# A change to a kernel

A Trainium2 kernel in raw Bass for eight cores. Each change is traced through the code before it is run; then its result is given, and at the end why.

## The inputs

From the reference program:

~~~python
D_MODEL = 1024
BATCH = 8
SEQ = 2048
DEPTH = 1
DEC_BATCH = 128
DEC_SEQ = 4
PAST_LEN = 16384
PAGE_SIZE = 128
N_META = 16
MIX_W = D_MODEL
POOL_W = MIX_W // 2
CONV_W = MIX_W - POOL_W
POOL_WINDOWS = (2, 4, 8, 16)
N_POOL_GROUPS = len(POOL_WINDOWS)
POOL_GC = POOL_W // N_POOL_GROUPS
POOL_BUF = max(POOL_WINDOWS) - 1
CONV_K = 3
D_FF = 2816
EPS = 1e-6
kernel_name = "hybrid_pool_shortconv_convffn_step"
def setup_inputs(seed: int = 0) -> dict:
    key = jax.random.key(seed)
    ks = jax.random.split(key, 20)
    n = jax.random.normal
    f32 = jnp.float32
    return {
        "x_prompt": n(ks[0], (BATCH, SEQ, D_MODEL), f32),
        "x_sample": n(ks[1], (DEC_BATCH, DEC_SEQ, D_MODEL), f32),
        "state_pool": n(ks[2], (DEPTH, DEC_BATCH, POOL_BUF, POOL_W), f32),
        "state_conv": n(ks[3], (DEPTH, DEC_BATCH, CONV_K - 1, CONV_W), f32),
        "state_ffn": n(ks[4], (DEPTH, DEC_BATCH, CONV_K - 1, 2 * D_FF), f32),
        "meta_tokens": n(ks[5], (N_META, D_MODEL), f32),
        "norm_mix": 1.0 + 0.05 * n(ks[6], (DEPTH, D_MODEL), f32),
        "w_in": n(ks[7], (DEPTH, D_MODEL, POOL_W + 3 * CONV_W), f32) * D_MODEL ** -0.5,
        "w_pool": n(ks[8], (DEPTH, N_POOL_GROUPS, POOL_GC, POOL_GC), f32) * POOL_GC ** -0.5,
        "pool_scale": 1.0 + 0.1 * n(ks[9], (DEPTH, POOL_W), f32),
        "conv_w": n(ks[10], (DEPTH, CONV_K, CONV_W), f32) * CONV_K ** -0.5,
        "w_out": n(ks[11], (DEPTH, MIX_W, D_MODEL), f32) * MIX_W ** -0.5,
        "norm_ffn": 1.0 + 0.05 * n(ks[12], (DEPTH, D_MODEL), f32),
        "w_up": n(ks[13], (DEPTH, D_MODEL, 2 * D_FF), f32) * D_MODEL ** -0.5,
        "ffn_conv_w": n(ks[14], (DEPTH, CONV_K, 2 * D_FF), f32) * CONV_K ** -0.5,
        "ffn_conv_b": 0.02 * n(ks[15], (DEPTH, 2 * D_FF), f32),
        "w_down": n(ks[16], (DEPTH, D_FF, D_MODEL), f32) * D_FF ** -0.5,
        "norm_final": 1.0 + 0.05 * n(ks[17], (D_MODEL,), f32),
    }
~~~

## The kernel

This version passes the check below. Parts that the changes do not touch are left out, as marked.

~~~python
from contextlib import ExitStack
import numpy as np
import concourse.bass as bass
import concourse.mybir as mybir
from concourse.bass_utils import run_bass_kernel_spmd
F32 = mybir.dt.float32
BF16 = mybir.dt.bfloat16
AF = mybir.ActivationFunctionType
ALU = mybir.AluOpType
D = 1024
NCORES = 8
SEQ = 2048
NMETA = 16
NSEQ = 16
DSEQ = 4
NPAD = 4
SOFF = NMETA + NPAD
NSM = SOFF + NSEQ * DSEQ
NQ = NSM // 4
DFF = 2816
NFF = 22
EPS = 1e-6
NST = 4
TW = 512
WINDOWS = (2, 4, 8, 16)
NSLOT = 8 + NFF
# ... lines 27 to 29 left out
NW = 4
NX = 5
C_G1, C_G2, C_PS, C_CW, C_FW, C_FB, NCST = 0, 8, 16, 20, 32, 164, 208
# ... lines 33 to 36 left out
    def __init__(self, eng, fn, deps, dsem, idx):
        self.eng = eng
        self.fn = fn
        self.deps = deps
        self.dsem = dsem
        self.idx = idx
        self.pos = None
        self.sig = None
        self.signal = False
class Prog:
    def __init__(self):
        self.ops = []
        self.last_writer = {}
        self.readers = {}
    def op(self, eng, fn, reads=(), writes=(), dsem=None):
# ... lines 52 to 69 left out
    def emit(self, nc, final_wait_ops=()):
# ... lines 71 to 98 left out
        with ExitStack() as es:
# ... lines 100 to 103 left out
            def run_stream(ename, eng):
                waited = {}
                for o in streams[ename]:
                    need = {}
                    for d in o.deps:
# ... lines 109 to 111 left out
                        if p.dsem is None and p.eng == o.eng and (o.eng == "pe" or o.pos - p.pos > SAME_ENG_DIST):
# ... lines 113 to 121 left out
                    if o.sig is not None:
                        ins.then_inc(sems[o.sig[0]], 16 if o.dsem is not None else 1)
# ... lines 124 to 144 left out
def build_nc():
    nc = bass.Bass("TRN2", target_bir_lowering=False)
    def din(name, shape):
        return nc.dram_tensor(name, shape, F32, kind="ExternalInput").ap()
    def dout(name, shape):
        return nc.dram_tensor(name, shape, F32, kind="ExternalOutput").ap()
    xp = din("xp", [SEQ, D])
# ... lines 152 to 155 left out
    w_pool = din("w_pool", [128, 512])
    cst = din("cst", [128, NCST])
# ... lines 158 to 169 left out
    P = Prog()
    finals = []
    with ExitStack() as es:
# ... lines 173 to 176 left out
        wslot = [sb(f"wslot{i}", [128, 8, 256], BF16)[:] for i in range(NW)]
        w_out_sb = sb("w_out_sb", [128, 8, D], BF16)
        w_down_sb = sb("w_down_sb", [128, NFF, D], BF16)
# ... lines 180 to 187 left out
        xrot = [sb(f"xrot{i}", [128, D]) for i in range(2)]
        hbuf = [sb(f"hbuf{i}", [128, D], BF16) for i in range(3)]
        hT = sb("hT", [128, 8, TW], BF16)
        aT = sb("aT", [128, 8, TW], BF16)
        actT = sb("actT", [128, NFF, TW], BF16)
# ... lines 193 to 195 left out
        def sm(shape, keys, dt=F32):
# ... lines 197 to 223 left out
        Um = [sm([31], [("Um", i), "zeros"]) for i in range(2)]
        Um.append(gfin_sb[:, 974:1005])
        Am = [[sm([31], [("smscr", 0)]) for i in range(2)], [gfin_sb[:, 608 + i * 31:639 + i * 31] for i in range(2)]]
        GCs = sm([NSM], ["GCs"])
        Xcv = [sm([NQ, 6], [("XcvN", i), ("XcvH", i), "zeros"]) for i in range(2)]
        Tcs = [sm([NQ, 4], [("Tcs", i)]) for i in range(2)]
        hTs = sm([8, NSM], ["hTs"], BF16)
        aTs = sm([8, NSM], [("aTs", k) for k in range(8)], BF16)
# ... lines 232 to 238 left out
        rs_all = sb("rs_all", [128, 64])
        Usave = sb("Usave", [128, 4, 15])
# ... lines 241 to 252 left out
        U = [carve(527) for _ in range(2)]
        AB = [carve(527) for _ in range(2)]
        GC = [carve(512)]
        CV = [carve(514) for _ in range(2)]
        TT = [carve(512) for _ in range(2)]
        assert off <= ARENA
# ... lines 259 to 265 stand in the diff
        TRF = [TR[i][:].rearrange("p a b -> p (a b)").bitcast(F32) for i in range(2)]
        NG = len(G)
        gctr = [0]
        trctr = [0]
# ... lines 270 to 272 left out
        def galloc(nref=1):
            assert gfree, "out of PSUM banks (program-order allocation)"
            i = gfree.pop(0)
            gref[i] = nref
            return i
        def gdone(i):
            gref[i] -= 1
            assert gref[i] >= 0
            if gref[i] == 0:
                gfree.append(i)
        def gk(g):
            return ("G", g)
        def gt(g):
            return ("Gt", g)
        def sub(g, k):
            return G[g][:, k * NSM:(k + 1) * NSM]
        S1T = ["arS1_dve", "arS1_pe", "arS1_pool"]
        S3T = ["arS3_act", "arS3_pool"]
        def cc(col):
            return cst_sb[:, col:col + 1]
        wslot += [sm_arena[:, r * D:(r + 1) * D].bitcast(BF16).rearrange("p (a b) -> p a b", b=256) for r in range(1, 8)]
        alias_keys = {NW + r - 1: sm_keys(r * D, (r + 1) * D) for r in range(1, 8)}
        alias_keys_x = sm_keys(0, D)
        x1 = [x1b[:, i, :] for i in range(4)] + [sm_arena[:, 0:D]]
        x1_first = [True]
        def xr_of(s, i):
            return (4 * s + i) % NX
        def load_x1(s, i):
            r = xr_of(s, i)
            r0 = (s * 4 + i) * 128
            extra = []
            if r == NX - 1 and x1_first[0]:
                x1_first[0] = False
                extra = alias_keys_x
            P.op("sp", lambda e: e.dma_start(out=x1[r], in_=xp[r0:r0 + 128, :]),
                 writes=[("x1", r)] + extra, dsem=f"D_x1_{r}")
        load_x1(0, 0)
        P.op("sp", lambda e: e.dma_start(out=cst_sb[:], in_=cst[:, :]), writes=["cst"], dsem="D_cst")
# ... lines 311 to 321 stand in the diff
        def load_gfin():
            P.op("sp", lambda e: e.dma_start(out=gfin_sb[:], in_=gfin[:, :]), writes=["gfin", ("smscr", 1), ("Um", 2), ("UsN", 2), ("UsH", 2)], dsem="D_gfin")
# ... lines 324 to 336 left out
        def mk_ident():
            t = gfin_sb[:, 0:128]
            P.op("pool", lambda e: e.memset(t, 0.0), writes=["gfin"])
# ... lines 340 to 346 stand in the diff
        for q in range(4):
            res_dma(w_out_sb[:, 2 * q:2 * q + 2, :].rearrange("p a b -> p (a b)"),
                    w_out[:, q * 2 * D:(q + 1) * 2 * D], [("wo", 2 * q), ("wo", 2 * q + 1)], f"D_wout{q}")
# ... lines 350 to 357 stand in the diff
            plan.append(("w", wi))
            plan += [("r", r) for r in RES_AFTER.get(wi, ())]
        assert [i for k, i in plan if k == "r"] == list(range(len(resident)))
        plan.reverse()
        free_slots = list(range(NW))
        slot_of = {}
        alias_done = set()
        def pump(upto=None):
            while plan:
                kind, i = plan[-1]
                if upto is not None and kind == "w" and i >= upto:
                    return
                if kind == "r":
                    plan.pop()
                    dst, src, key, name = resident[i]
                    P.op("pool", lambda e, dst=dst, src=src: e.dma_start(out=dst, in_=src), writes=key, dsem=name)
                    continue
                if not free_slots:
                    return
                plan.pop()
                slot = free_slots.pop(0)
                slot_of[i] = slot
                extra = []
                if slot >= NW and slot not in alias_done:
                    alias_done.add(slot)
                    extra = alias_keys[slot]
                t = wplan[i]
                P.op("pool", lambda e, slot=slot, t=t: e.dma_start(
                    out=wslot[slot].rearrange("p a b -> p (a b)"), in_=w_str[t, :, :]),
                    reads=[("x1", W_AFTER_X[i])] if i in W_AFTER_X else [], writes=[("W", slot)] + extra, dsem=f"D_w{slot}")
        wuse = [0]
        def next_weights():
            wi = wuse[0]
            wuse[0] += 1
            return slot_of[wi]
        def release(slot):
            free_slots.append(slot)
            pump()
        def norm_stats(src, nrows, junk, junkkey, srckeys, power=False):
            n = nctr[0]
# ... lines 398 to 408 left out
            P.op("act", lambda e: e.activation(out=rs_all[0:nrows, n:n + 1], in_=ss_all[0:nrows, n:n + 1], func=AF.Sqrt,
                                               scale=1.0 / D, bias=epst[0:nrows, :]),
                 reads=[("ss", n), "epst"], writes=[("rs", n)])
            return n
        def norm_recip(n, nrows):
            P.op("dve", lambda e: e.reciprocal(out=rs_all[0:nrows, n:n + 1], in_=rs_all[0:nrows, n:n + 1]),
                 reads=[("rs", n)], writes=[("rs", n)])
        class Steps:
            def __init__(self, *fns):
                self.fns = list(fns)
            def step(self):
                self.fns.pop(0)()
# ... lines 421 to 430 stand in the diff
                         reads=list(srckeys) + [("rs", n)], writes=[hk])
# ... lines 432 to 453 left out
        def v3(ap, b=4):
            return ap.rearrange("p (a b) -> p a b", b=b)
# ... lines 456 to 462 left out
        def load_xrot(s, i):
# ... lines 464 to 477 stand in the diff
                    ins = e.matmul(out_ap, lhsT=wslot[slot][:, k, half * 128:(half + 1) * 128],
                                   rhs=rhsT[:, k, c0:c0 + ncols], start=(k == 0), stop=(k == nk - 1))
                return ins
            P.op("pe", f, reads=[("W", slot)] + rhs_keys, writes=[g] if isinstance(g, tuple) else [gk(g), gt(g)])
# ... lines 482 to 572 stand in the diff
                P.op("pool", lambda e: e.tensor_copy(out=us[:, :, 0:15], in_=stp_sb[:, j, :, :]),
# ... lines 574 to 578 left out
                si = 0
                while m < W:
                    lo = 15 - (W - 2 * m)
# ... lines 582 to 597 left out
                def comb_op():
                    P.op("dve", comb, reads=[("smscr", sc), ("Um", b), ("UsN", b), "invcnt"],
# ... lines 600 to 652 stand in the diff
                def hist(e):
# ... lines 654 to 664 left out
                P.op("dve", lambda e: e.scalar_tensor_tensor(out=t[:], in0=x[:, :, 2:6], scalar=cc(C_CW + 3 * j + 2),
# ... lines 666 to 692 stand in the diff
            for gi in range(0, nk, per):
                ks = korder[gi:gi + per]
                def f(e, ks=ks, gi=gi):
                    for n, k in enumerate(ks):
                        first = (gi + n == 0)
# ... lines 698 to 703 left out
        def resid(dst, nrows, dkey, ga, gb):
# ... lines 705 to 710 left out
            gdone(gb)
# ... lines 712 to 724 stand in the diff
                P.op("pe", lambda e, h=h: e.matmul(G[gab[h]][:, :], lhsT=w_pool_sb[:, g, :],
                                                   rhs=w_out_sb[:, g, h * 512:(h + 1) * 512], start=True, stop=True),
                     reads=[("wpool", g), ("wo", g)], writes=[gk(gab[h]), gt(gab[h])])
            P.op("act", lambda e: e.activation(out=w_out_sb[:, g, 0:512], in_=G[gab[0]][:, :], func=AF.Copy),
                 reads=[gk(gab[0])], writes=[("wo", g), gt(gab[0])])
            P.op("act", lambda e: e.activation(out=w_out_sb[:, g, 512:1024], in_=G[gab[1]][:, :], func=AF.Copy),
                 reads=[gk(gab[1])], writes=[("wo", g), gt(gab[1])])
            gdone(gab[0])
            gdone(gab[1])
        WDOWN_KEYS = [("wdown", q) for q in range(11)]
        def mm_part(lhsT_of_k, lkey_of_k, nrows, wsb, wkeys, ks, first, last, ga, gb):
            def f(e):
                for n, k in enumerate(ks):
                    st, sp = first and n == 0, last and n == len(ks) - 1
                    e.matmul(G[ga][0:nrows, :], lhsT=lhsT_of_k(k), rhs=wsb[:, k, 0:512], start=st, stop=sp)
# ... lines 740 to 747 stand in the diff
            r = xr_of(s, i)
            resid(x1[r], 128, ("x1", r), *gab)
            hb, hk = next_hb()
# ... lines 751 to 757 stand in the diff
            ks = S2_KORDER[:5]
            mm_part(lambda k: aTs[:, k, 0:NSM], lambda k: ("aTs", k), NSM, w_out_sb, WOUT_KEYS, ks, True, False, ga, gb)
            mid()
            ks = S2_KORDER[5:]
# ... lines 762 to 768 left out
        def stage3(s, hook=None):
            small = (s == 0)
# ... lines 771 to 839 left out
            for j in range(NFF):
# ... lines 841 to 855 left out
                if small and j == 1:
# ... lines 857 to 863 left out
                    gsm = small_mm(nslot)
# ... lines 865 to 867 left out
                gsm = None
                if j + 1 < NFF:
                    nslot = next_weights()
                    if small:
# ... lines 872 to 878 stand in the diff
            xi = j % 2
# ... lines 880 to 917 left out
        def final_norm_store(dst, nrows, dkey, junk, junkkey, out_ap, src_rows, dsem):
            n = norm_stats(dst[0:nrows, :], nrows, junk, junkkey, [dkey])
            def out():
# ... lines 921 to 925 left out
                finals.append(P.op("sp", lambda e: e.dma_start(out=out_ap, in_=dst[lo:hi, :]), reads=[dkey], dsem=dsem))
            return out
        def s4_mm(i, ks, first, last, gab):
            mm_part(lambda k: actT[:, k, i * 128:(i + 1) * 128], lambda k: ("actT", k, i), 128, w_down_sb, WDOWN_KEYS,
                    ks, first, last, *gab)
        def s4_post(s, i, gab):
            r = xr_of(s, i)
            resid(x1[r], 128, ("x1", r), *gab)
            r0 = (s * 4 + i) * 128
            hb, hk = next_hb(False)
            return final_norm_store(x1[r], 128, ("x1", r), hb[:, :], hk, yp[r0:r0 + 128, :], (0, 128), f"D_y_{r}")
        ALLK = list(range(NFF))
        def s4_block(s, i):
            gab = (galloc(), galloc())
            s4_mm(i, ALLK, True, True, gab)
            return lambda: s4_post(s, i, gab)
        def s4_last(s, i):
# ... lines 943 to 973 left out
            for h, eng in ((0, "sp"), (1, "act")):
# ... lines 975 to 979 left out
                finals.append(P.op(eng, lambda e, hs_=hs_: e.dma_start(out=yp[r0:r0 + 128, hs_], in_=x[:, hs_]),
                                   reads=[kk], dsem=f"D_yl{h}"))
        def s4_small():
            ga, gb = galloc(), galloc()
            mm_tok(lambda k: actTs[:, k, 0:NSM], lambda k: ("actTs", k), NSM, w_down_sb, WDOWN_KEYS, ALLK, 1, ga, gb)
            resid(xs_sb, NSM, "xs", ga, gb)
            return final_norm_store(xs_sb, NSM, "xs", hs[0:NSM, :], "hs", ys[:, :], (SOFF, NSM), "D_ys")
        def window(s):
# ... lines 988 to 1020 left out
            gab = (galloc(), galloc())
            s4_mm(3, ALLK[0:8], True, False, gab)
            n2[3].step()
            n2[2].step()
            s4_mm(3, ALLK[8:16], False, False, gab)
# ... lines 1026 to 1036 stand in the diff
            finals.append(P.op("sp", lambda e: e.dma_start(out=o_pool_p[:, :], in_=Usave[:].rearrange("p a b -> p (a b)")),
                               reads=[("Usave", j) for j in range(4)], dsem="D_o1"))
            finals.append(P.op("sp", lambda e: e.dma_start(out=o_conv_p[:, :], in_=CVsave[:].rearrange("p a b -> p (a b)")),
                               reads=[("CVsave", j) for j in range(4)], dsem="D_o2"))
            finals.append(P.op("sp", lambda e: e.dma_start(out=o_ffn_p[:, :], in_=OFp[:].rearrange("p a b -> p (a b)")),
                               reads=[("OFp", c) for c in range(44)], dsem="D_o3"))
# ... lines 1043 to 1052 left out
        def keep_busy(n):
            def f(e):
                for _ in range(n):
                    ins = e.matmul(G[5][:, 0:128], lhsT=ident[:], rhs=ident[:], start=True, stop=True)
                return ins
            P.op("pe", f, reads=["ident"], writes=[gk(5), gt(5)])
        keep_busy(48)
        nb = [norm1_block(0, 0), norm1_block(0, 1)]
        nb[0].step()
        nb[1].step()
        nb[0].step()
        keep_busy(8)
# ... lines 1065 to 1108 stand in the diff
            if j == 0:
                n2.append(s2_small_post(*gab_s))
# ... lines 1111 to 1128 stand in the diff
                for i in range(2):
                    s4_mm(i, ALLK[0:NFF - 3], True, False, gabs[i])
                for i in range(2):
                    for k in ALLK[NFF - 3:]:
                        s4_mm(i, [k], False, k == NFF - 1, gabs[i])
                    s4_post(s, i, gabs[i])()
# ... lines 1135 to 1143 stand in the diff
        P.emit(nc, final_wait_ops=finals)
    return nc
# ... lines 1146 to 1148 left out
def kernel(x_prompt, x_sample, state_pool, state_conv, state_ffn, meta_tokens,
# ... lines 1150 to 1155 left out
    cst = np.zeros((128, NCST), np.float32)
# ... lines 1157 to 1167 left out
    for i, pair in enumerate(S1_PAIRS_G):
        for h, (kind, j) in enumerate(pair):
# ... lines 1170 to 1212 left out
    return tuple(np.ascontiguousarray(o.astype(np.float32)) for o in outs)
~~~

## The check

Each version is built for the chip and then run in the instruction-level simulator with its race detector on. The run must end, and the outputs must be finite and agree with the reference within bounds. A version can fail by a data race, a semaphore race, a deadlock, NaN or inf, wrong values, a read of memory that it has not written, or a refusal by the build. The simulator fills memory that was never written with NaN and refuses most reads of bytes that still belong to an earlier tile. The race detector takes semaphore waits and drains, with what follows from them, as order. Queue order serves between TensorE's matmuls and transposes, except in the row-tile case below; on another engine it does not order a compute instruction's write after an earlier compute instruction's read, whatever the distance. It also counts as data races, when nothing orders them, two engines on one PSUM bank and 32-partition quadrant, reads included; two matmuls from different row tiles of one tiling mode into one bank and quadrant; and two Pool instructions in which different Q7 cores both read or both write the same 16 partitions, the cores being counted from each operand's start partition. A wait on an engine's compute instruction covers its earlier compute instructions. Most reads of SBUF or PSUM bytes last written under another tensor's name are refused, padding included.

## Change 1, to the kernel above

~~~diff
--- before.py
+++ after.py
@@ -259,7 +259,24 @@
         NT1P = 5
         T1p = [arena[:, i * 1028:(i + 1) * 1028].rearrange("p (h n) -> p h n", h=2) for i in range(NT1P)]
         assert NT1P * 1028 <= ARENA
-        wp_f32 = actT[:, 0:2, :].rearrange("p a b -> p (a b)").bitcast(F32)
+        wp_f32 = actT[:, 16:18, :].rearrange("p a b -> p (a b)").bitcast(F32)
+        def wd_f32(q0, q1):
+            return w_down_sb[:, 2 * q0:2 * q1, :].rearrange("p a b -> p (a b)").bitcast(F32)
+        xt1 = [wd_f32(5, 6), wd_f32(6, 7)]
+        scr = wd_f32(7, 11)
+        U2 = [scr[:, 0:527], scr[:, 527:1054]]
+        AB2 = [scr[:, 1054:1581], scr[:, 1581:2108]]
+        GC2 = [scr[:, 2108:2620]]
+        TT2 = [scr[:, 2620:3132], scr[:, 3132:3644]]
+        T1SET = dict(U=U2, AB=AB2, GC=GC2, TT=TT2, tag="2", wd=[("wdown", q) for q in range(7, 11)])
+        def hT_of(s):
+            if s < 2:
+                return actT[:, 8 * s:8 * s + 8, :], lambda i, s=s: [("actT", j, i) for j in range(8 * s, 8 * s + 8)]
+            return hT, lambda i: [("hT", i)]
+        def aT_of(s):
+            if s == 1:
+                return hT, lambda k, i: ("hT", i)
+            return aT, lambda k, i: ("aT", k, i)
         EsV = Esave[:].rearrange("p (h c) t -> p h c t", h=2)
         G = [psum(f"G{i}", [128, TW]) for i in range(6)]
         TR = [psum(f"TR{i}", [128, 8, 128], BF16) for i in range(2)]
@@ -311,11 +328,21 @@
         for i in range(1, 4):
             load_x1(0, i)
         P.op("sp", lambda e: e.dma_start(out=xs_sb[0:NSM, :], in_=xsm[:, :]), writes=["xs"], dsem="D_xs")
+        def t1_src(i):
+            if i < 2:
+                return xrot[i][:], [("xrot", i)]
+            return xt1[i - 2], [("wdown", 3 + i)]
+        def load_t1(i):
+            dst, keys = t1_src(i)
+            P.op("sp", lambda e: e.dma_start(out=dst, in_=xp[(4 + i) * 128:(5 + i) * 128, :]),
+                 reads=[("W", 1)], writes=keys, dsem=f"D_xt1_{i}")
         def load_states_s1():
+            for i in range(4):
+                load_t1(i)
             P.op("sp", lambda e: e.dma_start(out=stc_sb.rearrange("p a b c -> p (a b c)"), in_=st_conv[:, :]),
                  writes=[("stc", j) for j in range(4)], dsem="D_stc")
             P.op("sp", lambda e: e.dma_start(out=stp_sb.rearrange("p a b c -> p (a b c)"), in_=st_pool[:, :]),
-                 reads=[("W", 1)], writes=[("stp", j) for j in range(4)], dsem="D_stp")
+                 writes=[("stp", j) for j in range(4)], dsem="D_stp")
         def load_states_s3():
             P.op("sp", lambda e: e.dma_start(out=stf_sb.rearrange("p a b c -> p (a b c)"), in_=st_ffn[:, :]),
                  reads=[("aT", 5, 0)], writes=[("stf", c) for c in range(44)], dsem="D_stf")
@@ -340,7 +367,9 @@
             P.op("pool", lambda e: e.affine_select(out=t, in_=t, pattern=[[-1, 128]], compare_op=ALU.not_equal, fill=1.0,
                                                    base=0, channel_multiplier=1), reads=["gfin"], writes=["gfin"])
             P.op("pool", lambda e: e.tensor_copy(out=ident[:], in_=t), reads=["gfin"], writes=["ident"])
-        wplan = [t for _ in range(NST) for t in range(NSLOT)]
+        wplan = list(range(NSLOT)) + list(range(8, NSLOT))
+        for _ in range(NST - 2):
+            wplan += list(range(NSLOT))
         resident = []
         def res_dma(dst, src, key, name):
             resident.append((dst, src, key, name))
@@ -350,8 +379,8 @@
         for q in range(11):
             res_dma(w_down_sb[:, 2 * q:2 * q + 2, :].rearrange("p a b -> p (a b)"),
                     w_down[:, q * 2 * D:(q + 1) * 2 * D], [("wdown", q)], f"D_wdown{q}")
-        RES_AFTER = {3: (0, 1), 5: (2,), 7: (3,), 11: (4, 5, 6, 7, 8, 9, 10), 16: (11,), 20: (12,), 25: (13,),
-                     29: (14,)}
+        RES_AFTER = {3: (0, 1), 4: (2, 3), 5: (4,), 6: (5,), 7: (6, 7), 9: (8,), 13: (9,), 15: (10,), 17: (11,), 20: (12,),
+                     23: (13,), 26: (14,)}
         W_AFTER_X = {0: 0, 1: 2}
         plan = []
         for wi in range(len(wplan)):
@@ -421,10 +450,16 @@
             def __call__(self):
                 while self.fns:
                     self.step()
-        def norm_transpose(src, nrows, srckeys, hb, hk, dstT, col0, gcol, dstkeys, power=False):
+        def norm_transpose(src, nrows, srckeys, hb, hk, dstT, col0, gcol, dstkeys, power=False, act_scale=False):
             hbv = hb[0:nrows, :]
             n = norm_stats(src, nrows, hbv, hk, srckeys, power)
             def scale():
+                if act_scale:
+                    if not power:
+                        norm_recip(n, nrows)
+                    P.op("act", lambda e: e.activation(out=hbv, in_=src, func=AF.Copy, scale=rs_all[0:nrows, n:n + 1]),
+                         reads=list(srckeys) + [("rs", n)], writes=[hk])
+                    return
                 if power:
                     P.op("dve", lambda e: e.tensor_scalar(out=hbv, in0=src, scalar1=rs_all[0:nrows, n:n + 1],
                                                           scalar2=None, op0=ALU.mult),
@@ -464,14 +499,17 @@
             b = 4 * s + i
             P.op("sp", lambda e: e.dma_start(out=xrot[b % 2][:], in_=xp[b * 128:b * 128 + 128, :]),
                  writes=[("xrot", b % 2)], dsem=f"D_xrot{b % 2}")
-        def norm1_block(s, i, power=False):
+        def norm1_block(s, i, power=False, act_scale=False):
             if s == 0:
-                src, sk = x1[i], ("x1", i)
+                src, sk = x1[i], [("x1", i)]
+            elif s == 1:
+                src, sk = t1_src(i)
             else:
                 b = 4 * s + i
-                src, sk = xrot[b % 2][:], ("xrot", b % 2)
+                src, sk = xrot[b % 2][:], [("xrot", b % 2)]
             hb, hk = next_hb()
-            return norm_transpose(src, 128, [sk], hb, hk, hT, i * 128, C_G1, [("hT", i)], power)
+            dst, keys = hT_of(s)
+            return norm_transpose(src, 128, sk, hb, hk, dst, i * 128, C_G1, keys(i), power, act_scale)
         def mm_feat(slot, half, rhsT, rhs_keys, ncols, out_ap, g, nk=8, c0=0):
             def f(e):
                 for k in range(nk):
@@ -482,91 +520,97 @@
         S1_PAIRS = S1_PAIRS_G
         POST_RANK = {("u", False): 0, ("u", True): 0, ("gb", True): 1, ("v", True): 2, ("gc", True): 3, ("gc", False): 1,
                      ("gb", False): 2}
-        U_AT = ({3: (1, 1, 4), 2: (2, 2, 5), 1: (4, 4, 8), 0: (7, 7, 8)}, {3: (0,), 2: (1,), 1: (4,), 0: (7,)})
-        def stage1(s, mid=None):
-            small = (s == 0)
-            hkeys = [("hT", i) for i in range(4)]
-            slots = {}
-            hold = []
-            head = {}
-            if small:
-                for pi in range(2):
-                    head[pi] = (next_weights(), [galloc(), galloc()])
-                slot, gg = head[0]
-                for c0 in (0, 256):
-                    for half in range(2):
-                        mm_feat(slot, half, hT, [("hT", c0 // 128), ("hT", c0 // 128 + 1)], 256,
-                                G[gg[half]][:, c0:c0 + 256], gg[half], c0=c0)
-                mid()
-                slot, gg = head[1]
+        U_AT = ({3: (1, 1, 4), 2: (2, 2, 5), 1: (4, 4, 8), 0: (7, 7, 8)}, {3: (1,), 2: (2,), 1: (4,), 0: (8,)},
+                {3: (0,), 2: (1,), 1: (4,), 0: (7,)})
+        T0SET = dict(U=U, AB=AB, GC=GC, TT=TT, tag="", wd=[])
+        class Stage1:
+            def __init__(self, s):
+                self.s = s
+                self.small = (s == 0)
+                self.bs = T1SET if s == 1 else T0SET
+                self.src, keys = hT_of(s)
+                self.keys = keys
+                self.hkeys = [k for i in range(4) for k in keys(i)]
+                self.slots = {}
+                self.hold = []
+                self.banks = {}
+                self.pi = 0
+            def cols(self, pi, slot, c0, c1):
+                if pi not in self.banks:
+                    self.banks[pi] = [galloc(), galloc()]
+                gg = self.banks[pi]
+                ks = [k for i in range(c0 // 128, c1 // 128) for k in self.keys(i)]
                 for half in range(2):
-                    mm_feat(slot, half, hT, hkeys, TW, G[gg[half]][:, :], gg[half])
-            for pi, pair in enumerate(S1_PAIRS):
-                if pi in head:
-                    slot, gg = head[pi]
-                    gsm = galloc(2)
-                else:
-                    slot = next_weights()
-                    gsm = galloc(2) if small else None
-                if pi not in head:
-                    gg = [galloc(), galloc()]
-                    for half in range(2):
-                        mm_feat(slot, half, hT, hkeys, TW, G[gg[half]][:, :], gg[half])
+                    mm_feat(slot, half, self.src, ks, c1 - c0, G[gg[half]][:, c0:c1], gg[half], c0=c0)
+            def smalls(self, slot):
+                i = trctr[0] % 2
+                trctr[0] += 1
+                for half in range(2):
+                    mm_feat(slot, half, hTs, ["hTs"], NSM, TRF[i][:, half * NSM:(half + 1) * NSM], ("TR", i))
+                return i
+            def pair(self, slot, free):
+                s, small, bs, pi = self.s, self.small, self.bs, self.pi
+                self.pi += 1
+                pair = S1_PAIRS[pi]
+                if pi not in self.banks:
+                    self.cols(pi, slot, 0, TW)
+                gg = self.banks[pi]
+                gsm = self.smalls(slot) if small else None
                 for half, (kind, j) in enumerate(pair):
-                    slots[(kind, j)] = (gg[half], gsm, half)
-                if small:
-                    for half in range(2):
-                        mm_feat(slot, half, hTs, ["hTs"], NSM, sub(gsm, half), gsm)
-                release(slot)
+                    self.slots[(kind, j)] = (gg[half], gsm, half)
+                if free:
+                    release(slot)
                 for half, (kind, j) in sorted(enumerate(pair), key=lambda t: POST_RANK[t[1][0], "v" in (pair[0][0], pair[1][0])]):
-                    g = slots[(kind, j)][0]
+                    g = self.slots[(kind, j)][0]
                     if kind == "u":
-                        main_u_out(j, g)
+                        main_u_out(j, g, bs)
                         rest = small_u(j, gsm, half) if small else None
-                        fin_u = main_u(s, j, g)
-                        at = U_AT[min(s, 1)][j]
-                        hold.append((at[0], fin_u))
+                        fin_u = main_u(s, j, g, bs)
+                        at = U_AT[min(s, 2)][j]
+                        self.hold.append((at[0], fin_u))
                         if small:
                             cell = []
-                            hold.append((at[1], lambda rest=rest, cell=cell: cell.append(rest())))
-                            hold.append((at[2], lambda cell=cell: cell[0]()))
+                            self.hold.append((at[1], lambda rest=rest, cell=cell: cell.append(rest())))
+                            self.hold.append((at[2], lambda cell=cell: cell[0]()))
                     elif kind == "gc":
-                        gc_out(g, gsm if small else None, half)
+                        gc_out(g, gsm if small else None, half, bs)
                     elif kind == "v":
                         rest = small_cv(j, gsm, half) if small else None
-                        main_cv(s, j, g)
+                        main_cv(s, j, g, bs)
                         if rest is not None:
                             rest()
                     elif kind == "gb":
                         bj = j % 2
-                        P.op("dve", lambda e, g=g, j=j, bj=bj: e.tensor_tensor(
-                            out=aT[:, 4 + j, :], in0=G[g][:, :], in1=TT[bj], op=ALU.mult),
-                            reads=[gk(g), ("TT", bj)], writes=[("aT", 4 + j, i) for i in range(4)] + [gt(g), "arS1_dve"])
+                        dst, dk = aT_of(s)
+                        P.op("dve", lambda e, g=g, j=j, bj=bj, dst=dst: e.tensor_tensor(
+                            out=dst[:, 4 + j, :], in0=G[g][:, :], in1=bs["TT"][bj], op=ALU.mult),
+                            reads=[gk(g), ("TT" + bs["tag"], bj)] + bs["wd"],
+                            writes=[dk(4 + j, i) for i in range(4)] + [gt(g), "arS1_dve"])
                         gdone(g)
                         if small:
                             P.op("dve", lambda e, gsm=gsm, half=half, j=j, bj=bj: e.tensor_tensor(
-                                out=v3(aTs[:, 4 + j, :]), in0=v3(sub(gsm, half)), in1=Tcs[bj][:], op=ALU.mult),
-                                reads=[gk(gsm), ("Tcs", bj)], writes=[("aTs", 4 + j), gt(gsm)])
-                            gdone(gsm)
-                if small and pi == 1:
-                    scale_wpool()
-                if small and pi in (4, 5):
-                    fold(2 * pi - 8)
-                    fold(2 * pi - 7)
-                for fn in [f for (at, f) in hold if at == pi]:
+                                out=v3(aTs[:, 4 + j, :]), in0=v3(subT(gsm, half)), in1=Tcs[bj][:], op=ALU.mult),
+                                reads=[("TR", gsm), ("Tcs", bj)], writes=[("aTs", 4 + j)])
+                self.flush(pi)
+            def flush(self, pi):
+                for fn in [f for (at, f) in self.hold if at == pi]:
                     fn()
-            return [f for (at, f) in hold if at >= len(S1_PAIRS)]
+        def stage1(s):
+            st = Stage1(s)
+            for _ in S1_PAIRS:
+                st.pair(next_weights(), True)
+        def subT(i, half):
+            return TRF[i][:, half * NSM:(half + 1) * NSM]
         def small_u(j, gsm, half):
             W = WINDOWS[j]
             b = (0, 2, 1, 0)[j]
             sc = j % 2
             um, us = Um[b], Us[b]
-            sp_ap = sub(gsm, half)
+            sp_ap = subT(gsm, half)
             P.op("act", lambda e: e.activation(out=um[:, 15:31], in_=sp_ap[:, 0:16], func=AF.Copy),
-                 reads=[gk(gsm), "zeros"], writes=[("Um", b), gt(gsm)])
+                 reads=[("TR", gsm), "zeros"], writes=[("Um", b)])
             P.op("act", lambda e: e.activation(out=us[:, :, 15:19], in_=v3(sp_ap[:, SOFF:NSM]), func=AF.Copy),
-                 reads=[gk(gsm)], writes=[("UsN", b), gt(gsm)])
-            gdone(gsm)
+                 reads=[("TR", gsm)], writes=[("UsN", b)])
             P.op("act", lambda e: e.activation(out=Usave[:, j, :], in_=um[:, 16:31], func=AF.Copy),
                  reads=[("Um", b)], writes=[("Usave", j)])
             def rest():
@@ -600,53 +644,62 @@
                          writes=[("smscr", sc), ("aTs", j)])
                 return comb_op
             return rest
-        def main_u_out(j, g):
+        def main_u_out(j, g, bs):
             b = j % 2
-            u = U[b]
+            u, tag = bs["U"][b], bs["tag"]
             P.op("act", lambda e: e.activation(out=u[:, 15:527], in_=G[g][:, :], func=AF.Copy),
-                 reads=[gk(g)] + S3T, writes=[("UN", b), gt(g)])
+                 reads=[gk(g)] + S3T + bs["wd"], writes=[("UN" + tag, b), gt(g)])
             gdone(g)
-        def main_u(s, j, g):
+        def main_u(s, j, g, bs):
             W = WINDOWS[j]
             b = j % 2
-            u = U[b]
+            u, tag, ab = bs["U"][b], bs["tag"], "AB" + bs["tag"]
+            dst_a, dk = aT_of(s)
             P.op("act", lambda e: e.activation(out=u[:, 0:15], in_=Usave[:, j, :], func=AF.Copy),
-                 reads=[("Usave", j)] + S3T, writes=[("UH", b)])
+                 reads=[("Usave", j)] + S3T, writes=[("UH" + tag, b)])
             P.op("act", lambda e: e.activation(out=Usave[:, j, :], in_=u[:, 512:527], func=AF.Copy),
-                 reads=[("UN", b)], writes=[("Usave", j), "arS1_pool"])
-            def sums():
+                 reads=[("UN" + tag, b)], writes=[("Usave", j), "arS1_pool"])
+            uk = [("UH" + tag, b), ("UN" + tag, b)]
+            cell = [u]
+            def adds():
                 cur = u
                 m = 1
                 si = 0
                 while m < W:
                     lo = 15 - (W - 2 * m)
-                    dst = AB[si % 2]
-                    P.op("dve", lambda e, cur=cur, dst=dst, m=m, lo=lo: e.tensor_tensor(
+                    dst = bs["AB"][si % 2]
+                    P.op("pool" if tag else "dve", lambda e, cur=cur, dst=dst, m=m, lo=lo: e.tensor_tensor(
                         out=dst[:, lo:527], in0=cur[:, lo:527], in1=cur[:, lo - m:527 - m], op=ALU.add),
-                        reads=[("UH", b), ("UN", b), "AB"] + S3T, writes=["AB", "arS1_dve"])
+                        reads=uk + [ab] + S3T + bs["wd"], writes=[ab] + ([] if tag else ["arS1_dve"]))
                     cur = dst
                     m *= 2
                     si += 1
-                P.op("dve", lambda e, cur=cur: e.scalar_tensor_tensor(
-                    out=aT[:, j, :], in0=cur[:, 15:527], scalar=1.0 / W, in1=u[:, 15:527], op0=ALU.mult, op1=ALU.subtract),
-                    reads=["AB", ("UN", b)] + S3T, writes=[("aT", j, i) for i in range(4)] + ["arS1_dve"])
+                cell[0] = cur
+            def sums():
+                if not tag:
+                    adds()
+                cur = cell[0]
+                P.op("dve", lambda e: e.scalar_tensor_tensor(
+                    out=dst_a[:, j, :], in0=cur[:, 15:527], scalar=1.0 / W, in1=u[:, 15:527], op0=ALU.mult,
+                    op1=ALU.subtract),
+                    reads=[ab, ("UN" + tag, b)] + S3T + bs["wd"], writes=[dk(j, i) for i in range(4)] + ["arS1_dve"])
+            if tag:
+                adds()
             return sums
-        def gc_out(g, gsm, half):
-            P.op("act", lambda e: e.activation(out=GC[0], in_=G[g][:, :], func=AF.Copy),
-                 reads=[gk(g)] + S3T, writes=["GC", gt(g)])
+        def gc_out(g, gsm, half, bs):
+            P.op("act", lambda e: e.activation(out=bs["GC"][0], in_=G[g][:, :], func=AF.Copy),
+                 reads=[gk(g)] + S3T + bs["wd"], writes=["GC" + bs["tag"], gt(g)])
             gdone(g)
             if gsm is not None:
-                P.op("act", lambda e: e.activation(out=GCs[:, :], in_=sub(gsm, half), func=AF.Copy),
-                     reads=[gk(gsm)], writes=["GCs", gt(gsm)])
-                gdone(gsm)
+                P.op("act", lambda e: e.activation(out=GCs[:, :], in_=subT(gsm, half), func=AF.Copy),
+                     reads=[("TR", gsm)], writes=["GCs"])
         def small_cv(j, g_v, h_v):
             b = j % 2
             x = Xcv[b]
             t = Tcs[b]
-            v_ap = sub(g_v, h_v)
+            v_ap = subT(g_v, h_v)
             P.op("dve", lambda e: e.tensor_tensor(out=x[:, :, 2:6], in0=v3(v_ap), in1=v3(GCs[:, :]), op=ALU.mult),
-                 reads=[gk(g_v), "GCs"], writes=[("XcvN", b), gt(g_v)])
-            gdone(g_v)
+                 reads=[("TR", g_v), "GCs"], writes=[("XcvN", b)])
             P.op("act", lambda e: e.activation(out=CVsave[:, j, :], in_=x[:, 3, 4:6], func=AF.Copy),
                  reads=[("XcvN", b)], writes=[("CVsave", j)])
             def rest():
@@ -666,27 +719,28 @@
                                                               in1=t[:], op0=ALU.mult, op1=ALU.add),
                      reads=[("XcvN", b), ("Tcs", b)], writes=[("Tcs", b)])
             return rest
-        def main_cv(s, j, g_v):
+        def main_cv(s, j, g_v, bs):
             b = j % 2
             cv = CV[b]
-            t = TT[b]
-            gcb = GC[0]
+            t = bs["TT"][b]
+            gcb = bs["GC"][0]
+            tk = ("TT" + bs["tag"], b)
             P.op("act", lambda e: e.activation(out=cv[:, 0:2], in_=CVsave[:, j, :], func=AF.Copy),
                  reads=[("CVsave", j)] + S3T, writes=[("CVH", b)])
             P.op("dve", lambda e: e.tensor_tensor(out=cv[:, 2:514], in0=G[g_v][:, :], in1=gcb, op=ALU.mult),
-                 reads=[gk(g_v), "GC"] + S3T, writes=[("CVN", b), gt(g_v), "arS1_dve"])
+                 reads=[gk(g_v), "GC" + bs["tag"]] + S3T + bs["wd"], writes=[("CVN", b), gt(g_v), "arS1_dve"])
             gdone(g_v)
             P.op("act", lambda e: e.activation(out=CVsave[:, j, :], in_=cv[:, 512:514], func=AF.Copy),
                  reads=[("CVN", b)], writes=[("CVsave", j), "arS1_pool"])
             P.op("dve", lambda e: e.tensor_scalar(out=t, in0=cv[:, 0:512], scalar1=cc(C_CW + 3 * j), scalar2=None,
                                                   op0=ALU.mult),
-                 reads=[("CVN", b), ("CVH", b), "cst"] + S3T, writes=[("TT", b)])
+                 reads=[("CVN", b), ("CVH", b), "cst"] + S3T + bs["wd"], writes=[tk])
             P.op("dve", lambda e: e.scalar_tensor_tensor(out=t, in0=cv[:, 1:513], scalar=cc(C_CW + 3 * j + 1), in1=t,
                                                           op0=ALU.mult, op1=ALU.add),
-                 reads=[("CVN", b), ("CVH", b), ("TT", b)], writes=[("TT", b)])
+                 reads=[("CVN", b), ("CVH", b), tk] + bs["wd"], writes=[tk])
             P.op("dve", lambda e: e.scalar_tensor_tensor(out=t, in0=cv[:, 2:514], scalar=cc(C_CW + 3 * j + 2), in1=t,
                                                           op0=ALU.mult, op1=ALU.add),
-                 reads=[("CVN", b), ("TT", b)], writes=[("TT", b), "arS1_dve"])
+                 reads=[("CVN", b), tk] + bs["wd"], writes=[tk, "arS1_dve"])
         def mm_tok(lhsT_of_k, lkey_of_k, nrows, wsb, wkeys, korder, ngrp, ga, gb):
             nk = len(korder)
             per = (nk + ngrp - 1) // ngrp
@@ -712,13 +766,13 @@
         S2_KORDER = [4, 5, 3, 2, 6, 1, 7, 0]
         WOUT_KEYS = [("wo", k) for k in range(8)]
         def load_wpool():
-            P.op("sp", lambda e: e.dma_start(out=wp_f32, in_=w_pool[:, :]), reads=[("W", 1)], writes=[("actT", 0, i) for i in range(4)]
-                 + [("actT", 1, i) for i in range(4)], dsem="D_wpool")
+            P.op("sp", lambda e: e.dma_start(out=wp_f32, in_=w_pool[:, :]), writes=[("actT", 16, i) for i in range(4)]
+                 + [("actT", 17, i) for i in range(4)], dsem="D_wpool")
         def scale_wpool():
             for g in range(4):
                 P.op("act", lambda e, g=g: e.activation(out=w_pool_sb[:, g, :], in_=wp_f32[:, g * 128:(g + 1) * 128],
                                                         func=AF.Copy, scale=cc(C_PS + g)),
-                     reads=[("actT", 0, 0), "cst"], writes=[("wpool", g)])
+                     reads=[("actT", 16, 0), ("actT", 17, 0), "cst"], writes=[("wpool", g)])
         def fold(g):
             gab = (galloc(), galloc())
             for h in range(2):
@@ -740,8 +794,9 @@
                     ins = e.matmul(G[gb][0:nrows, :], lhsT=lhsT_of_k(k), rhs=wsb[:, k, 512:1024], start=st, stop=sp)
                 return ins
             P.op("pe", f, reads=[lkey_of_k(k) for k in ks] + list(wkeys), writes=[gk(ga), gk(gb), gt(ga), gt(gb)])
-        def s2_mm(i, ks, first, last, gab):
-            mm_part(lambda k: aT[:, k, i * 128:(i + 1) * 128], lambda k: ("aT", k, i), 128, w_out_sb,
+        def s2_mm(s, i, ks, first, last, gab):
+            src, key = aT_of(s)
+            mm_part(lambda k: src[:, k, i * 128:(i + 1) * 128], lambda k: key(k, i), 128, w_out_sb,
                     [("wo", k) for k in ks],
                     ks, first, last, *gab)
         def s2_post(s, i, gab):
@@ -751,7 +806,7 @@
             return norm_transpose(x1[r], 128, [("x1", r)], hb, hk, aT, i * 128, C_G2, [("aT", k, i) for k in range(8)])
         def s2_block(s, i):
             gab = (galloc(), galloc())
-            s2_mm(i, S2_KORDER, True, True, gab)
+            s2_mm(s, i, S2_KORDER, True, True, gab)
             return s2_post(s, i, gab)
         def s2_small_mm(mid):
             ga, gb = galloc(), galloc()
@@ -872,7 +927,7 @@
                         gsm = small_mm(nslot)
                 release(slot)
                 post(j, gs, gsm)()
-                if small:
+                if hook is not None:
                     hook(j)
             prev_tail()
         def small_bufs(j):
@@ -1026,11 +1081,49 @@
             n2[3].step()
             s4_mm(3, ALLK[16:NFF], False, True, gab)
             return lambda: s4_post(s, 3, gab)()
-        def sample_state_outputs():
+        def window0():
+            s = 0
+            g2 = (galloc(), galloc())
+            s2_mm(1, 0, S2_KORDER, True, True, g2)
+            n2 = [s2_post(1, 0, g2)]
+            gabs = [(galloc(), galloc()) for _ in range(2)]
+            for i in range(2):
+                s4_mm(i, ALLK[0:NFF - 3], True, False, gabs[i])
+                if i == 0:
+                    n2[0].step()
+            for i in range(2):
+                for k in ALLK[NFF - 3:]:
+                    s4_mm(i, [k], False, k == NFF - 1, gabs[i])
+                s4_post(s, i, gabs[i])()
+                load_x1(1, i + 1)
+            n2[0].step()
+            s4_block(s, 2)()()
+            load_x1(1, 3)
+            s4_small()()
+            free_slots.extend(range(NW, NW + 7))
+            pump()
+            for i in range(1, 4):
+                n2.append(s2_block(1, i))
+                if i >= 2:
+                    n2[i - 1].step()
+                if i >= 3:
+                    n2[i - 2].step()
+            load_xrot(2, 0)
+            load_xrot(2, 1)
+            gab = (galloc(), galloc())
+            s4_mm(3, ALLK[0:8], True, False, gab)
+            n2[3].step()
+            n2[2].step()
+            s4_mm(3, ALLK[8:16], False, False, gab)
+            n2[3].step()
+            s4_mm(3, ALLK[16:NFF], False, True, gab)
+            return lambda: s4_post(s, 3, gab)()
+        def sample_state_outputs_s1():
             finals.append(P.op("sp", lambda e: e.dma_start(out=o_pool_s[:, :], in_=stp_sb.rearrange("p a b c -> p (a b c)")),
                                reads=[("stp", j) for j in range(4)], dsem="D_o4"))
             finals.append(P.op("sp", lambda e: e.dma_start(out=o_conv_s[:, :], in_=stc_sb.rearrange("p a b c -> p (a b c)")),
                                reads=[("stc", j) for j in range(4)], dsem="D_o5"))
+        def sample_state_outputs():
             finals.append(P.op("sp", lambda e: e.dma_start(out=o_ffn_s[:, :], in_=stf_sb.rearrange("p a b c -> p (a b c)")),
                                reads=[("stf", c) for c in range(44)], dsem="D_o6"))
         def prompt_state_outputs():
@@ -1065,44 +1158,80 @@
         nb.append(norm1_block(0, 2))
         nb[2].step()
         nb[1].step()
-        keep_busy(8)
+        nb[2].step()
         nb.append(norm1_block(0, 3))
         nb[3].step()
-        nb[2].step()
+        S, T = Stage1(0), Stage1(1)
+        ws = [next_weights()]
+        S.cols(0, ws[0], 0, 256)
+        S.cols(0, ws[0], 256, 384)
         nb[3].step()
+        S.cols(0, ws[0], 384, 512)
         nbs = norm_transpose(xs_sb[0:NSM, :], NSM, ["xs"], hs, "hs", hTs, 0, C_G1, ["hTs"])
         nbs.step()
-        after = stage1(0, nbs)
+        ws.append(next_weights())
+        S.cols(1, ws[1], 0, 512)
+        nbs.step()
+        nt = [norm1_block(1, i, act_scale=True) for i in range(2)]
+        S.pair(ws[0], False)
+        nt[0].step()
+        nt[1].step()
+        S.pair(ws[1], False)
+        nt[0].step()
+        nt[1].step()
+        nt += [norm1_block(1, i, act_scale=True) for i in range(2, 4)]
+        scale_wpool()
+        def S_pair():
+            ws.append(next_weights())
+            S.pair(ws[-1], False)
+        def T_pair():
+            T.pair(ws[T.pi], True)
+        S_pair()
+        nt[2].step()
+        nt[3].step()
+        nt[2].step()
+        nt[3].step()
+        T_pair()
+        for _ in range(4):
+            S_pair()
+            if S.pi == 6:
+                fold(0)
+                fold(1)
+            if S.pi == 7:
+                fold(2)
+                fold(3)
+            T_pair()
+        S_pair()
+        S.flush(8)
+        sample_state_outputs_s1()
         load_states_s3()
-        load_xrot(1, 0)
-        load_xrot(1, 1)
-        n2 = []
-        gab = (galloc(), galloc())
-        for k in S2_KORDER:
-            s2_mm(0, [k], k == S2_KORDER[0], k == S2_KORDER[-1], gab)
-        n2.append(s2_post(0, 0, gab))
-        for i in range(1, 4):
-            n2.append(s2_block(0, i))
-            n2[i - 1].step()
-            if i == 1:
-                for fn in after:
-                    fn()
-            if i >= 2:
-                n2[i - 2].step()
+        load_x1(1, 0)
+        T_pair()
+        n2 = [s2_block(0, 0)]
+        T_pair()
+        n2.append(s2_block(0, 1))
+        n2[0].step()
+        n2.append(s2_block(0, 2))
+        n2[0].step()
+        n2[1].step()
+        n2.append(s2_block(0, 3))
+        n2[1].step()
+        n2[2].step()
+        T_pair()
         load_gfin()
         gab_s = s2_small_mm(n2[2].step)
         n2[3].step()
+        T.flush(8)
         n1s = {}
         def n1_start(i):
-            n1s[i] = norm1_block(1, i, True)
+            n1s[i] = norm1_block(2, i, True, True)
         def n1_scale(i):
             n1s[i].step()
-            if i < 2:
-                load_xrot(1, i + 2)
+            load_xrot(2 if i < 2 else 3, (i + 2) % 4)
         def n1_turn(i):
             n1s[i].step()
         N1_AT = {}
-        for i, j0 in ((0, 2), (1, 3), (2, 8), (3, 9)):
+        for i, j0 in ((0, 2), (1, 4), (2, 9), (3, 11)):
             for fn, dj in ((n1_start, 0), (n1_scale, 2), (n1_turn, 4)):
                 N1_AT.setdefault(j0 + dj, []).append((fn, i))
         def s3_hook(j):
@@ -1111,18 +1240,17 @@
                 n2[3]()
             elif j == 1:
                 n2[4]()
+        def n1_hook(j):
             for fn, i in N1_AT.get(j, ()):
                 fn(i)
         for s in range(NST):
             last = (s == NST - 1)
-            if 0 < s < NST - 2:
-                load_xrot(s + 2, 0)
-                load_xrot(s + 2, 1)
             if s == 0:
                 stage3(0, s3_hook)
                 sample_state_outputs()
-            else:
-                stage3(s)
+                window0()()
+                continue
+            stage3(s, n1_hook if s == 1 else None)
             if last:
                 prompt_state_outputs()
                 gabs = [(galloc(), galloc()) for _ in range(2)]
@@ -1135,9 +1263,6 @@
                 s4_block(s, 2)()()
                 s4_last(s, 3)
                 continue
-            if s == 0:
-                load_xrot(2, 0)
-                load_xrot(2, 1)
             stage1(s + 1)
             post3 = window(s)
             post3()
~~~

### Trace

1. Hunks in order.
 - Views: `wp_f32` moves to actT rows 16-17; `xt1`, `U2`, `AB2`, `GC2`, `TT2` are carved from w_down_sb; `hT_of` and `aT_of` choose actT, hT or aT.
 - Loads: `load_t1` for four blocks, keys xrot and wdown 5, 6.
 - Weight plan: entries 0-7 are no longer repeated for tile 1; `RES_AFTER` is retimed.
 - Norm: `act_scale` adds a ScalarE scale.
 - Stage 1: becomes class `Stage1`. Its small-batch products move from a G bank (`galloc(2)`, `sub`) to a TR bank (`smalls`, `subT`). Buffer set `bs` and tags are added; T's adds go on Pool.
 - wpool keys, `s2_mm(s, ...)`, the stage 3 hook, `window0`, split state outputs, and a driver that interleaves S (tile 0) with T (tile 1).

2. Sizes of the carved views. `wd_f32(7, 11)` covers w_down rows 14-21, 8*1024 bf16 = 4096 fp32. `TT2` ends at 3644, so it fits. `xt1` views are 2*1024 bf16 = 1024 fp32, one block row. `TRF` is 8*128 bf16 = 512 fp32; two halves of NSM = 84 take 168. All fit.

3. Are w_down loads able to land under T's scratch? Resident indices are 0-3 w_out and 4-14 w_down, so q5 is index 9, issued after wi 13, and q7 is index 11, after wi 17. S holds slots until T frees them, four slots in all. When T has released its eighth pair, wi has reached 11. The q5 load is therefore traced after T's pairs. T's late `sums` for u0 at flush 8 reads `bs["wd"]`, and the driver runs `T.flush(8)` before stage 3 releases more slots. Closed by `reads=... + bs["wd"]` before those writes.

4. Can slots run out? After `S_pair()` with S.pi = 3, entries 0, 1, 2 are held; `T_pair` frees 0. In the loop, S takes entry 3 with 1, 2 held, and so on; the last `S_pair` takes 7 with 5, 6 held. At most three are held out of NW = 4. No missing `slot_of`.

5. Banks in G: `S.cols(0, ...)` takes 2 and `S.cols(1, ...)` takes 2 more, 4 of at most 6. Each pair returns both through `gdone`. Later pairs hold two. `fold` takes two each and returns them. No assertion visible here.

6. Small products. `smalls` writes both halves into one bank: `TRF[i][:, half * NSM:(half + 1) * NSM]` under key `("TR", i)`. The readers are:
 - small_u, ScalarE, twice: `reads=[("TR", gsm), "zeros"], writes=[("Um", b)]` and `reads=[("TR", gsm)], writes=[("UsN", b)]`.
 - gc_out, ScalarE: `reads=[("TR", gsm)], writes=["GCs"]`.
 - small_cv, VectorE: `reads=[("TR", g_v), "GCs"], writes=[("XcvN", b)]`.
 - gb, VectorE: `reads=[("TR", gsm), ("Tcs", bj)], writes=[("aTs", 4 + j)]`.
 Before the change every one of these also wrote `gt(gsm)`, which made one reader follow the other. No such write stands now. Does any pair place a ScalarE reader beside a VectorE reader?

7. `S1_PAIRS_G` is left out, but printed lines restrict it. The 16 halves are u, gc, v, gb for j = 0..3, in 8 pairs. `U_AT[2]` gives `3: (0,)` and `2: (1,)`. `flush` compares `at == pi` after posting, so u3 is in pair 0 and u2 in pair 0 or 1. `GC` has one buffer, so gc of a channel is posted in a pair before its v (rank v 2, gc 3) and no other gc between; gb follows v.
 - U buffers go by `b = j % 2`. At s = 0, u3's sums read U[1] at flush 1 and u2's read U[0] at flush 2. In the earlier code too, u1 posted in pair 0 or 1 would overwrite U[1] before that; u0 likewise cannot come before pair 3.
 - If pair 0 were (u3, u2), pair 1 would need the first gc with a partner that is not v, not gb, not a second gc, not u1 and not u0. None is left.
 - So pair 0 is u3 with a gc, and u2 is in pair 1. Its partner cannot be gb (no v yet), a gc (the first v still needs `GC`), u1 or u0. It is a v.

8. Pair 1 at s = 0, then. `POST_RANK` gives u 0 and v 2, so u2 is posted first. Order as traced:
 - PE: two `mm_feat` calls into TR bank i, half 0 and half 1.
 - ScalarE: `main_u_out`, then small_u's two reads of TR bank i, Usave, then `main_u`'s copies.
 - VectorE: small_cv's `in0=v3(v_ap)` from the same TR bank i, all 128 partitions.
 Both wait on PE for `("TR", i)`. VectorE's other keys are `"GCs"`, written by ScalarE in pair 0 and so before small_u2, and `("XcvN", b)` with its earlier users. Neither covers small_u2.

9. Could another queued wait order them by way of earlier instructions? On VectorE the `act_scale` steps put `norm_recip` between pairs 0 and 1; it waits on ScalarE's Sqrt, issued before small_u2. u2's `sums` and `rest` are held until flush 2. On ScalarE, the scale waits on that reciprocal, which precedes small_cv, and nothing in small_u2 waits on small_cv. ScalarE's first wait on small_cv is the CVsave copy, which follows the u reads. Neither read is ordered with the other.

10. Does two reads suffice for a fault? The Trainium skill's PSUM page says any two of TensorE, ScalarE and VectorE on one bank and 32-partition quadrant collide, ScalarE-read with VectorE-read included, even at disjoint columns. Half 0 and half 1 lie in one 2 KiB bank. Could `Prog.op` serialise TR readers by itself? Its body is left out; the G keys needed a separate `gt` key for exactly this, and nothing printed gives TR one.

11. Other pairs. A v beside a gc is ordered, since v reads GCs and the gc copy then writes it. A gb beside a u or gc would have the same hole as pair 1; the layout of those pairs is left out. The main products still write `gt(g)`.

12. T's Pool adds read and write SBUF only, legal for GpSimd, with the same partitions in every operand, so each core meets its own 16. The hT reuse by T's output is keyed `("hT", i)`. In S, sources are actT keys, and `wp_f32` is on rows 16-17, clear of rows 0-15. No earlier build refusal appears.

13. Ranking: the missing reader-to-reader order on the TR bank in pair 1 comes first and needs no particular schedule. Everything else traced closes. The forecast is a data race, the PSUM bank conflict between ScalarE's small_u and VectorE's small_cv.

Verdict before the run: it fails with a data race (chance of passing: 12 in 100).

### Result

The version failed with a data race.

~~~text
PsumBankConflict: PSUM bank conflict (core 0): DVE READ(TR0) and the earlier Activation READ(TR0) both use PSUM bank 6, partitions 0-31, and nothing orders them: the earlier instruction is Activation instruction #28 and engine DVE is only synchronized with Activation instructions through #23.
Prior Instruction I-4481 : ACT Activation out=[dt.float32@sm_arena_set+1279:[[8192, 128], [19, 16], [1, 4]]] in=[dt.float32@TR0_set+104:[[512, 128], [1, 64]], 0, 1, 0] func=ActivationFunctionType.Copy  update:S[E_act]++1
Current Instruction I-6011 : DVE TensorTensor out=[dt.float32@sm_arena_set+2386:[[8192, 128], [6, 21], [1, 4]]] in=[dt.float32@TR0_set:[[512, 128], [1, 84]], dt.float32@sm_arena_set+2300:[[8192, 128], [1, 84]]] op=AluOpType.mult  update:S[E_dve]++1
~~~

## Trying a fix

Steps 6 to 9 found this: I-4481, Activation #28, is the `("UsN", b)` copy from TR0+104 (84 + 20); I-6011 is `small_cv` at TR0+0, with DVE synchronized only through #23. Every small reader in stage 1 needs a shared written key per TR bank, the gb product included.

~~~diff
--- before.py
+++ after.py
@@ -591,5 +591,5 @@
                             P.op("dve", lambda e, gsm=gsm, half=half, j=j, bj=bj: e.tensor_tensor(
                                 out=v3(aTs[:, 4 + j, :]), in0=v3(subT(gsm, half)), in1=Tcs[bj][:], op=ALU.mult),
-                                reads=[("TR", gsm), ("Tcs", bj)], writes=[("aTs", 4 + j)])
+                                reads=[("TR", gsm), ("Tcs", bj)], writes=[("aTs", 4 + j), ("TRt", gsm)])
                 self.flush(pi)
             def flush(self, pi):
@@ -609,7 +609,7 @@
             sp_ap = subT(gsm, half)
             P.op("act", lambda e: e.activation(out=um[:, 15:31], in_=sp_ap[:, 0:16], func=AF.Copy),
-                 reads=[("TR", gsm), "zeros"], writes=[("Um", b)])
+                 reads=[("TR", gsm), "zeros"], writes=[("Um", b), ("TRt", gsm)])
             P.op("act", lambda e: e.activation(out=us[:, :, 15:19], in_=v3(sp_ap[:, SOFF:NSM]), func=AF.Copy),
-                 reads=[("TR", gsm)], writes=[("UsN", b)])
+                 reads=[("TR", gsm)], writes=[("UsN", b), ("TRt", gsm)])
             P.op("act", lambda e: e.activation(out=Usave[:, j, :], in_=um[:, 16:31], func=AF.Copy),
                  reads=[("Um", b)], writes=[("Usave", j)])
@@ -693,5 +693,5 @@
             if gsm is not None:
                 P.op("act", lambda e: e.activation(out=GCs[:, :], in_=subT(gsm, half), func=AF.Copy),
-                     reads=[("TR", gsm)], writes=["GCs"])
+                     reads=[("TR", gsm)], writes=["GCs", ("TRt", gsm)])
         def small_cv(j, g_v, h_v):
             b = j % 2
@@ -700,5 +700,5 @@
             v_ap = subT(g_v, h_v)
             P.op("dve", lambda e: e.tensor_tensor(out=x[:, :, 2:6], in0=v3(v_ap), in1=v3(GCs[:, :]), op=ALU.mult),
-                 reads=[("TR", g_v), "GCs"], writes=[("XcvN", b)])
+                 reads=[("TR", g_v), "GCs"], writes=[("XcvN", b), ("TRt", g_v)])
             P.op("act", lambda e: e.activation(out=CVsave[:, j, :], in_=x[:, 3, 4:6], func=AF.Copy),
                  reads=[("XcvN", b)], writes=[("CVsave", j)])
~~~

Each small reader of a TR bank in stage 1 now writes `("TRt", i)`, so a VectorE reader waits for the ScalarE reader traced before it, and the reverse. The reads of `("TR", i)` remain, so TensorE still waits for all of them before it refills the bank. New waits point only to earlier operations, so they close no cycle, and no space is added. The remaining risk is a second fault in the interleaved tiles, behind left-out lines, which the first one hid. Chance of passing: 83 in 100.

The patched version gave wrong values.

~~~text
output 0 (8, 2048, 1024): relative error 3.947e-02 (under 2e-2 is asked for); farthest at (0, 533, 431): 1.9762853384017944 for 2.461729049682617
output 1 (128, 4, 1024): relative error 3.802e-03 (under 2e-2 is asked for); farthest at (82, 3, 671): 1.3197816610336304 for 1.3405985832214355
output 2 (1, 8, 15, 512): relative error 2.895e-03 (under 2e-2 is asked for); farthest at (0, 2, 1, 509): -1.5312716960906982 for -1.543121576309204
output 3 (1, 8, 2, 512): relative error 4.069e-03 (under 2e-2 is asked for); farthest at (0, 5, 0, 499): -3.1616384983062744 for -3.1382901668548584
output 4 (1, 8, 2, 5632): relative error 4.461e-03 (under 2e-2 is asked for); farthest at (0, 0, 0, 2308): 0.3512572944164276 for 0.3735491633415222
output 5 (1, 128, 15, 512): relative error 1.490e-03 (under 2e-2 is asked for); farthest at (0, 104, 12, 42): 1.4881680011749268 for 1.5025105476379395
[cut]
~~~

### A second try, on top of the first

The first fault is gone: the conflict on TR0 no longer shows, and wrong values that it hid do. Only output 0 is out of bounds, farthest at token 533, in tile 1. There T has the tag "2", so `main_u` calls `adds()` at once, while `sums` is held until `U_AT[1]`. Pair 0 posts u3, whose four adds end in `AB2[1]`. Its `sums` is due at flush 1, but pair 1 first posts u2, whose second add overwrites `AB2[1]`. The key `"AB2"` orders these operations as traced, so the stale sum raises no race. The change's early `adds()` set it off. A repair must keep each result until its `sums`. Running the adds inside `sums`, still on Pool, does so for all four channels without guessing the left-out pairs.

~~~diff
--- before.py
+++ after.py
@@ -677,6 +677,5 @@
                 cell[0] = cur
             def sums():
-                if not tag:
-                    adds()
+                adds()
                 cur = cell[0]
                 P.op("dve", lambda e: e.scalar_tensor_tensor(
@@ -684,6 +683,4 @@
                     op1=ALU.subtract),
                     reads=[ab, ("UN" + tag, b)] + S3T + bs["wd"], writes=[dk(j, i) for i in range(4)] + ["arS1_dve"])
-            if tag:
-                adds()
             return sums
         def gc_out(g, gsm, half, bs):
~~~

Each T channel now runs its Pool adds and then its VectorE product with nothing of another channel traced between, so AB2 cannot be overwritten early. The U2 buffers were already kept until `sums`, which subtracts u. The adds move to their flushes, for u0 `T.flush(8)`, those of the other channels after more weight loads in the Pool queue; those loads wait only on matmuls that need none of these sums, and w_down q7 is traced later. A further value fault in tile 1 remains possible, but an error confined to one window of 16 fits a small deviation. Chance of passing: 88 in 100.

The patched version passed the check.

The run confirms both patches together; neither the gb key nor the gc_out key was tested alone, and the patched version was not run on a chip. The patches cure both faults. The second gives up T's early Pool adds, which now start at the flush. Setting `{3: (1,)` in `U_AT[1]` to `(0,)` would also read u3's sum before u2's adds. It was not tried, and with the early adds kept, u2's sum in `AB2[0]` would be safe only if the left-out pairs do not post u1 in pair 2. "Only output 0" holds for the six outputs printed. The pairs of u3 and u2 rest on step 7's inference from the left-out `S1_PAIRS_G`.

## Why change 1 failed

For the first fault, the deciding rule is the Trainium skill's PSUM page: two engines on one bank and quadrant collide, even for reads at disjoint columns. In the earlier kernel each small reader in stage 1 also wrote `gt(gsm)` (`gt(g_v)` in small_cv), so the second reader waited for the first. A chip would be harmed: overlapping reads raise `PSUM_COLLISION` and mostly return wrong data.

The second fault turns on another rule: dependencies keep the order in which operations are traced, and do not show that a buffer still holds the value its reader needs. Before the change the adds stood in `sums` beside their reader, so no other channel's adds could be traced between them.

The trace in hindsight. The forecast of a data race was right, and by the true cause. Steps 6 to 9 decided it. A second fault, which the race hid, was not foreseen.

Step 13 is false in "Everything else traced closes". Step 11 had left a gb beside a u or gc open, with the same missing order; the patched version orders that case too, through `("TRt", gsm)`. Step 12 looked at the partitions and cores of T's Pool adds, but not at when they are traced against the held `sums`, so the overwritten `AB2[1]` was missed. Step 7 had already placed u3 and u2, and `U_AT[1]` with `flush` after the posting gave the rest.

Steps 10 and 11 rested on left-out lines, the body of `Prog.op` and `S1_PAIRS_G`. The result settles that no hidden order joined the two readers. The message shows u on half 1 and v on half 0 but does not print the pair index, so pair 1 is likely. Whether any gb shares a pair with a u or gc stays open.

To carry over. When PSUM results move to another bank and their dependency keys change, check that readers on different engines that share a bank and quadrant are still ordered against each other, not only after the matmul, even where they read disjoint columns. When a producer is moved ahead of a consumer that is held back, check in traced order that nothing rewrites the shared buffer between them: a race detector accepts an ordered overwrite.
